# A change to a kernel

A Trainium2 kernel in raw Bass. Each change is traced through the code before it is run; then its result is given, and at the end why.

## The inputs

From the reference program:

~~~python
D_MODEL = 1024
BATCH = 1
SEQ = 256
DEPTH = 2
GRID_W = 64
CTX_LEN = 256
D_MIX = D_MODEL
HEAD_DIM = 64
ATT_W = D_MIX // 2
N_HEADS = ATT_W // HEAD_DIM
N_KV_HEADS = 2
GQA_GROUP = N_HEADS // N_KV_HEADS
KV_W = N_KV_HEADS * HEAD_DIM
CONV_W = D_MIX // 4
FOUR_W = D_MIX - ATT_W - CONV_W
FOUR_HEADS = 4
FOUR_HEAD_DIM = FOUR_W // FOUR_HEADS
CONV_K = 31
WINDOW = 128
BLOCK = 128
ROPE_BASE = 10000.0
EPS = 1e-6
NEG_INF = -1e30
SPLITS = (ATT_W, KV_W, KV_W, ATT_W, CONV_W, CONV_W, CONV_W, FOUR_W, FOUR_W)
IN_W = ATT_W + 2 * KV_W + ATT_W + 3 * CONV_W + 2 * FOUR_W
DEPTH_2 = 1
ROPE_THETA = 10000.0
RMS_EPS = 1e-6
Q_BLOCK = 128
A_HEADS = 8
A_KV_HEADS = 2
IDX_HEADS = 4
IDX_DIM = 64
TOPK_MAX = 256
B_PATTERNS = ((128, 1), (512, 4), (2048, 16))
B_N_GROUPS = 3
B_HEADS = 8
MEM_LEN = 256
M_HEADS = 4
M_HEAD_DIM = 128
BRANCH_WIDTH = 512
N_BRANCHES = 3
MOE_GROUPS = 4
EXPERTS_PER_GROUP = 4
N_EXPERTS = 16
MOE_TOPK = 2
EXPERT_HIDDEN = 512
IN_WIDTH = 6212
def setup_inputs(seed=0):
    out = dict(first_inputs(seed))
    for name, value in second_inputs(seed + 1).items():
        if name != "x":
            out[name + "_2"] = value
    return out
def setup_inputs(seed=0):
    import zlib
    import numpy as np
    out = dict(_drawn_inputs(seed))
    spreads = {}
    factors = {'attn_sink': 8.0,
     'conv_b': 3.333,
     'conv_ln_g': 4.75,
     'conv_ln_b': 3.989,
     'b_four': 4.503,
     'g_mem_2': 8.0,
     'b_gate_2': 2.725,
     'b_group_2': 29.84,
     'b_sub_2': 43.792,
     'g_final_2': 7.774,
     'g_ffn_2': 6.942}
    for name, (base, spread) in spreads.items():
        noise = np.random.default_rng([zlib.crc32(name.encode()), seed]).standard_normal(out[name].shape)
        drawn = base * np.exp(spread * noise) if base else spread * noise
        out[name] = jnp.asarray(drawn.astype(out[name].dtype))
    for name, factor in factors.items():
        out[name] = (out[name] * factor).astype(out[name].dtype)
    return out
~~~

## The kernel

This version passes the check below. Parts that the changes do not touch are left out, as marked.

~~~python
from contextlib import ExitStack
import numpy as np
import concourse.bass as bass
from concourse import mybir
ALU = mybir.AluOpType
ACT = mybir.ActivationFunctionType
AX = mybir.AxisListType
F32 = mybir.dt.float32
P = 128
D = 1024
KT = D // P
SEQ = 256
TT = SEQ // P
DEPTH = 2
HEADS, KVH, HD = 8, 2, 64
# ... lines 16 to 22 left out
CB, CA, KK, VV, QQ, FU, GA, GC, GF = 0, 2, 4, 5, 6, 10, 12, 16, 18
IN1 = 20
AQ, AK, IQ, IK, BQ, BK, AV, BV = 0, 4, 5, 7, 8, 20, 35, 36
MQ = (32, 33, 34, 48)
IN2 = 49
MK, MV = IN2, IN2 + 4
ROPED2 = list(range(32))
AT = {t: t for t in ROPED2} | {MQ[i]: 32 + i for i in range(4)} | {MK + i: (37, 39, 36, 38)[i] for i in range(4)}
ADA = 24
ROPED1 = [KK, QQ, QQ + 1, QQ + 2, QQ + 3]
FIRST1 = [CB, CB + 1, CA, CA + 1, *ROPED1, GF, VV, FU, FU + 1, GF + 1]
TILES1 = [t for t in FIRST1 if t not in (VV, FU, FU + 1)]
GATES = IN1 - len(FIRST1)
FIRST_PAIRED = (4 + FIRST1.index(KK)) // 2
# ... lines 37 to 54 left out
def fill_of(layer, what, x):
    n = ADA_BLOCKS + len(FILLS[0]) * layer + FILLS[layer].index((what, x))
    if layer:
        return n, n % 2, n - 1
    bank = 1 if what == "ada" or x == GATES - 1 else 0
    before = [fill_of(0, *f)[0] for f in FILLS[0][:n - ADA_BLOCKS] if (f[0] == "ada") == bank]
    return n, bank, before[-1] + 1 if before else ADA_BLOCKS - 1 + bank
NORM_ORDER = (((0, 1),), ((0,), (1,)))
PAIRED = ((KK, QQ), (QQ + 1, QQ + 2), (QQ + 3, GF))
# ... lines 64 to 76 stand in the diff
FIRST_V = (4 + 14 + 4 * 8 + 6 + 2 * (KT + 2) + IN1 + BV) // 2
PADDED = N_HEAD_BLOCKS + N_HEAD_BLOCKS % 2
UNIT = 2
SLOTS = 6
BASE = PADDED // UNIT
PAIR_UNITS = 12
PAIRS = N_EXP // 2
N_UNITS = BASE + PAIRS * PAIR_UNITS
# ... lines 85 to 113 left out
for _name, _w in [("cos", 256), ("sin", 256), ("dft0", 256), ("dft1", 256), ("bc", 128), ("bs", 128),
# ... lines 115 to 125 left out
def constants():
# ... lines 127 to 141 left out
    def rope(c, table, half, pos_of):
        d = i % 32
        freq = f(10000.0) ** (-np.arange(half, dtype=f) / f(half))
        ang = (pos_of[d // half][:, tok].astype(f) * freq[d % half][:, None]).astype(f)
        c[:, slice(*table["cos"])] = np.cos(ang)
        c[:, slice(*table["sin"])] = np.sin(ang) * np.where(i % HD < 32, -1, 1)[:, None]
# ... lines 148 to 170 left out
def build(nc, w_stream, ada_in, x_in, mem_in, cols_in, wfour_in, wsmall_in, c0_in, c1_in, c2_in, slots_in, mv_kept, mem_kept, slots, rows, out):
    ctx = ExitStack()
    with ctx:
        def sb(name, shape):
            return ctx.enter_context(nc.sbuf_tensor(name, shape, F32))
        def sem(name):
            return ctx.enter_context(nc.semaphore(name))
        ring = sb("ring", [P, SLOTS, UNIT, KT * P])
        X = sb("X", [P, 2, KT, SEQ])
        H = sb("H", [P, 2, KT, SEQ])
        PR = sb("PR", [P, 2 * IN1, SEQ])
        UN = sb("UN", [P, 4352])
        Y = sb("Y", [P, 16, SEQ])
        NB = sb("NB", [P, 2048])
        RS, RI, SA = (NB[:, n:n + 512] for n in (0, 512, 1024))
        RT = NB[:, 1536:2048].rearrange("p (b n) -> p b n", b=2)
# ... lines 187 to 196 left out
        SQ = sb("SQ", [P, 2, 512])
# ... lines 198 to 202 left out
        MORE = sb("MORE", [P, 2048])
# ... lines 204 to 240 left out
        E1 = PR.rearrange("p t n -> p (t n)")
# ... lines 242 to 253 left out
        YG = [Y.rearrange("p t n -> p (t n)")[:, q * D:(q + 1) * D] for q in range(4)]
# ... lines 255 to 262 left out
        T_IN = Y.rearrange("p t n -> p (t n)").rearrange("p (q k n) -> p q k n", q=4, k=4)
        T_IN = [T_IN[:, q, :, :] for q in range(4)]
        T_OUT = SP[:, 4 * 772:].rearrange("p (q k n) -> p q k n", q=3, k=4)
        T_OUT = [FT, *(T_OUT[:, q, :, :] for q in range(3))]
        V_T = [SP[:, 3072 * g:3072 * (g + 1)].rearrange("p (q k n) -> p q k n", q=3, k=4) for g in range(2)]
        V_T = [[x[:, q, :, :] for q in range(3)] for x in V_T]
        V_T.append([x.rearrange("p (k n) -> p k n", k=4) for x in (MORE[:, 0:1024], MORE[:, 1024:2048], X1[:, 1024:2048])])
        V_S = H[:, 1, :, :].rearrange("p k n -> p (k n)").rearrange("p (q k n) -> p q k n", q=4, k=4)
# ... lines 271 to 276 stand in the diff
        for whole, tiles in ((RO, (("logits", 20), ("place", 16), ("weight1", 16), ("weight2", 16), ("d", 5), ("e", 5), ("gap", 4),
                                   ("group", 4), ("is_top_g", 4), ("count_g", 4), ("top_g", 1), ("sum", 1))),
                             (UN[:, 4096:4352], (("is_top", 16), ("count", 16), ("first", 16), ("rest", 16), ("second", 16),
                                                 ("both", 16), ("top_1", 4), ("top_2", 4), ("w1", 1), ("w2", 1)))):
            n = 0
            for name, w in tiles:
                RF[name] = whole[:, n:n + TT * w].rearrange("p (t n) -> p t n", t=TT)
                n += TT * w
        lin = [ctx.enter_context(nc.psum_tensor(f"lin{i}", [P, 512], F32)) for i in range(2)]
        aux = [ctx.enter_context(nc.psum_tensor(f"aux{i}", [P, 512], F32)) for i in range(2)]
        sc = ctx.enter_context(nc.psum_tensor("sc", [P, 2, 1024], F32))
        Y1, X0, H1 = (x.rearrange("p k n -> p (k n)") for x in (Y, X[:, 0, :, :], H[:, 1, :, :]))
        ASIDE = {
            0: UN[:, 0:2048], 1: UN[:, 2048:4096], 2: SP[:, 0:2048], 3: SP[:, 2048:4096], 4: SP[:, 4096:6144],
            5: E1[:, 6144:8192], 6: E1[:, 8192:10240], 7: CW[:, 0:2048], 8: CW[:, 2048:4096], 9: MORE[:, 0:2048], 10: X1[:, 0:2048],
            11: Y1[:, 0:2048], 12: Y1[:, 2048:4096], 19: H1[:, 0:2048], 20: NB[:, 0:2048], 21: X0[:, 0:2048]}
        SPLIT = (SQ.rearrange("p b n -> p (b n)"), E1[:, 3584:4608])
        split_in = sem("split_in")
        aside_in = {n: sem(f"aside_in{n}") for n in ASIDE}
        ADA0 = [x.rearrange("p (k n) -> p k n", n=512) for x in (
            Y1[:, 0:2048], Y1[:, 2048:4096], *(E1[:, a:a + 2048] for a in range(0, 10240, 2048)), MORE[:, 0:2048])]
# ... lines 298 to 301 left out
        unit_in = [sem(f"unit_in{i}") for i in range(SLOTS)]
        unit_free = sem("unit_free")
        def place_of(n):
# ... lines 305 to 309 left out
            slot = (BASE + place - RING_AT) % SLOTS
            return ring[:, slot, :, :].rearrange("p b n -> p (b n)"), unit_in[slot], len(range(slot, BASE, SLOTS)) + n // PLACES + 1
# ... lines 312 to 318 left out
        aux_ready, aux_taken = sem("aux_ready"), sem("aux_taken")
        scores_ready, scores_taken = sem("scores_ready"), sem("scores_taken")
# ... lines 321 to 328 left out
        weights_mixed, tokens_mixed, half_in = (sem(n) for n in ("weights_mixed", "tokens_mixed", "half_in"))
        quarter_made, quarter_read, quarter_added = (sem(n) for n in ("quarter_made", "quarter_read", "quarter_added"))
# ... lines 331 to 358 left out
        def t1(name):
            return cb[:, slice(*C1[name])]
        def t2(name):
            return cb[:, slice(*C2[name])]
        def in_banks(n):
            return sc[:, n % 2, 0:SEQ], aux[n % 2][:, 0:SEQ], sc[:, (n + 1) % 2, 512:512 + SEQ]
        def out_banks(p):
            return lin[p % 2][:, 0:SEQ], sc[:, p % 2, 0:SEQ], sc[:, p % 2, 512:512 + SEQ]
        def out_at(p, product):
            x = p % 2
            return 14 * (p // 2) + {1: 1 + x, 5: 3 + x, 2: 5 + x, 6: 7 + x, 7: 9 + x, 3: 11 + x, 4: 13 + x}[product]
        def out_final(t):
# ... lines 371 to 376 stand in the diff
        def g_at(c, x, product):
            return G_PART + 14 * c + {1: 1, 2: 3, 6: 5, 5: 7, 7: 9, 3: 11, 4: 13}[product] + x
        def g_read(c, x, product):
            return G_READ + 10 * c + {1: 1, 6: 3, 5: 5, 7: 7, 4: 9}[product] + x
        def g_added(c, x, product):
            return G_ADDED + 6 * c + {2: 1, 5: 3, 3: 5}[product] + x
        def gate_unit(c, x):
            return FIRST_GATE + 2 * c + x + 3 * (c // 2)
# ... lines 385 to 387 left out
        def GT(t, b):
            n = 3 * t + b
            return H[:, 1, 2 + n, :] if n < 6 else Y[:, 6 + n, :] if n < EARLY else PR[:, n, :]
        def item(q, ks, mask, vs, bank, scale, sink=None, to=None, qs=None):
            return dict(qs=qs or [q], ks=ks, mask=mask, vs=vs, bank=bank, scale=scale, sink=sink, to=to,
                        w=sum(k.shape[-1] for k in ks))
        HALVES = [slice(0, HD), slice(HD, P)]
        def layer_items(layer):
            found = []
            for s in range(2 if layer == 0 else 1):
                for j in range(4):
                    for t in range(TT):
                        c = slice(t * P, (t + 1) * P)
                        for g, rows in enumerate(HALVES):
                            if s == 0:
                                ks, mask, chunks = [P1[rows, KK, :, :].rearrange("p s n -> p (s n)")], t1(f"band{t}"), range(4)
                            else:
                                ks, mask, chunks = [P1[rows, KK, 1, :]], t1("band0")[:, 256:512], (2, 3)
# ... lines 406 to 409 left out
        def branch_a():
            return [item(PR[rows, AT[AQ] + j, t * P:(t + 1) * P], [PR[rows, AT[AK], 0:P * (t + 1)]], MA[:, t, 0:P * (t + 1)],
                         [AVT[:, x, rows] for x in range(t + 1)], (rows, slice(0, P)), HD ** -0.5,
                         to=Y[:, j, t * P:(t + 1) * P])
# ... lines 414 to 416 left out
        def branch_b():
            return [item(None, [PR[rows, AT[BK] + 4 * g + j, t * P if g else 0:(t + 1) * P if g else SEQ] for g in range(3)],
                         t2(f"dil{t}"),
# ... lines 420 to 424 left out
        def branch_m():
            return [item(PR[:, AT[MQ[h]], t * P:(t + 1) * P], [PR[:, AT[MK + h], :]], t2("zero"),
                         [MVT[:, x, h * P:(h + 1) * P] for x in range(TT)], (slice(0, P), slice(t * P, (t + 1) * P)), P ** -0.5,
                         to=Y[:, 8 + h, :])
# ... lines 429 to 436 left out
        IDX_TURN = first["abm"]
# ... lines 438 to 449 left out
        block = ctx.enter_context(nc.Block())
        @block.tensor
        def _(pe):
# ... lines 453 to 462 left out
            def aux_bank(key=None):
                n = at["aux"]
                if n >= 2:
                    pe.wait_ge(aux_taken, n - 1)
# ... lines 467 to 488 left out
            def product(dst, rhs, wait_k=None, order=range(KT)):
# ... lines 490 to 497 left out
            def unit_of_pair():
                u = at["block"] // UNIT
                at["block"] += UNIT
                at["owed"], at["open"] = at["owed"] + at["open"], 0
                pe.wait_ge(unit_in[u % SLOTS], 16 * (u // SLOTS + 1))
                return ring[:, u % SLOTS, :, :]
            def quarter(dst, left, right, start=True):
                for i in range(4):
                    m = mm(dst, left[:, i * P:(i + 1) * P], right[:, i, :], start=start and i == 0, stop=i == 3, skip_group_check=True)
                    if i < 3:
                        frees(m)
                return m
            def paired_in(n):
                w, (s1, s2, s4) = unit_of_pair(), S_IN[n]
                lo, hi = LO_HI
                t1, t3, t2, t4 = T_IN
# ... lines 514 to 537 left out
            def paired_out(first_p):
                couple = (first_p, first_p + 1)
                hi, lo = LO_HI
                t1, t3, t2, t4 = T_OUT
# ... lines 542 to 785 left out
            for layer in range(DEPTH):
                L = f"l{layer}"
                ns = 2 if layer == 0 else 1
                for t in TILES1[4:] if layer == 0 else TILES1:
# ... lines 790 to 796 left out
                    if layer == 0 and t == GF:
                        pe.wait_ge(consts_in, 3 * 16)
                        for l in range(DEPTH):
                            if l == 0:
                                pe.wait_ge(quarter_added, 3 * (len(PAIRED) - 1))
                                mm(sc[:, l, 512:1024], t1("bc"), wfour[:, l, :, :], start=True, stop=True).then_inc(four_ready, 1)
                            mm(lin_bank(("four", l))[:, :], t1("bs"), wfour[:, l, :, :], start=True, stop=True).then_inc(lin_ready, 1)
                            if l == 1:
                                pe.wait_ge(quarter_added, 3 * len(PAIRED))
                                mm(sc[:, l, 512:1024], t1("bc"), wfour[:, l, :, :], start=True, stop=True).then_inc(four_ready, 1)
# ... lines 807 to 816 left out
                for s in range(ns):
                    bank = lin_bank((L, "dft", s))
                    for f in range(2):
                        for t in range(TT):
                            m = mm(bank[:, f * 256:(f + 1) * 256], FT[:, s * TT + t, f * P:(f + 1) * P], t1(f"dft{t}"), start=t == 0, stop=t == 1)
# ... lines 822 to 838 left out
                for t in range(2):
                    m = mm(bank[:, 0:n], t0("ones_c"), SQ[:, t, 0:n], start=t == 0, stop=t == 1)
# ... lines 841 to 853 left out
            HB = H[:, 0].rearrange("p k (i two) -> p two k i", two=TT)
            def sixteenth(dst, left, right, start=True):
                for i in range(4):
                    m = mm(dst, left[:, i, :], right[:, i, :], start=start and i == 0, stop=i == 3, skip_group_check=True)
                    if i < 3:
                        frees(m)
                return m
            def paired_values(g):
                lo, hi = (unit_of_weights() for _ in range(2))
                s1, s3, s2, s4 = (V_S[:, q, :, :] for q in range(4))
# ... lines 864 to 870 stand in the diff
                    pe.wait_ge(quarter_added, V_ADDED + 3 * (g - 1))
                sixteenth(alpha, HB[:, 0, 0:4, :], lo[:, :, 0:SEQ]).then_inc(quarter_made, 1)
                sixteenth(beta, HB[:, 0, 4:8, :], hi[:, :, 0:SEQ]).then_inc(quarter_made, 1)
                pe.wait_ge(quarter_read, V_READ + 5 * g + 1)
                pe.wait_ge(tokens_mixed, V_TOKENS + 4)
                pe.wait_ge(weights_mixed, V_WEIGHTS + 4 * g + 3)
                sixteenth(alpha, s2, t2, start=False).then_inc(quarter_made, 1)
                sixteenth(gamma, s1, t1).then_inc(quarter_made, 1)
                pe.wait_ge(quarter_read, V_READ + 5 * g + 2)
                sixteenth(alpha, s3, lo[:, :, SEQ:512], start=False).then_inc(quarter_made, 1)
                pe.wait_ge(quarter_read, V_READ + 5 * g + 3)
                sixteenth(gamma, s4, hi[:, :, SEQ:512], start=False).then_inc(quarter_made, 1)
                pe.wait_ge(quarter_read, V_READ + 5 * g + 4)
# ... lines 884 to 893 stand in the diff
                        (lambda k: pe.wait_ge(normed["mix"], k + 1)) if t == 0 else None).then_inc(lin_ready, 1)
                if t == AV + 13:
                    pe.wait_ge(quarter_read, V_READ + 5 * 3)
                    pe.wait_ge(quarter_added, V_ADDED + 3 * 3)
                    turn_tile(("in2", AV), turn["in2", AV], 0, TT)
                if t == BQ:
                    bank = aux_bank("iw")
                    pe.wait_ge(iw_in, 1)
# ... lines 902 to 904 left out
                if t == BQ + 2:
                    pe.wait_ge(roped, 5 * DEPTH + 8)
                    pe.wait_ge(key_doubled, 1)
                    for tt in range(TT):
                        s, w = IDX_TURN + tt, P * (tt + 1)
                        pe.wait_ge(scores_taken, s - 1)
                        for h in range(4):
                            r = slice(h % 2 * HD, h % 2 * HD + HD)
                            a = h % 2 * 512 + h // 2 * w
                            m = mm(sc[:, s % 2, a:a + w], PR[r, AT[IQ] + h // 2, tt * P:(tt + 1) * P],
                                   PR[r, AT[IK], 0:w], start=True, stop=True, skip_group_check=True)
                        m.then_inc(scores_ready, 1)
            pe.wait_ge(roped, 5 * DEPTH + len(ROPED2))
            pe.wait_ge(mv_in, 16)
            pe.wait_ge(aux_taken, turn["turn", ("in2", AV)] + 1)
            pe.wait_ge(idx_mask, 1)
            def paired_gates(c):
                lo, hi = LO_HI
                h11, h12 = H[:, 0, 0:4, 0:P], H[:, 0, 0:4, P:SEQ]
                h21, h22 = H[:, 0, 4:8, 0:P], H[:, 0, 4:8, P:SEQ]
                t1, t3, t2, t4 = (G_T[:, q, :, :] for q in range(4))
                w = {}
                for x in range(2):
                    assert at["block"] // UNIT == gate_unit(c, x)
                    w[x] = unit_of_pair()
                    if c == 0 and x == 0:
                        pe.wait_ge(scores_taken, scored_first["abm"] + len(STAGES["abm"]))
                        pe.wait_ge(fill_taken, GATES_FROM + EARLY)
                        pe.wait_ge(lin_taken, at["lin"])
                    if c:
                        pe.wait_ge(quarter_added, g_added(c - 1, x, 3))
                    if c >= 2:
                        pe.wait_ge(quarter_read, g_read(c - 2, x, 4))
                    quarter(g_banks(c, x)[0], w[x][:, 0, lo], h11).then_inc(quarter_made, 1)
                for x in range(2):
                    quarter(g_banks(c, x)[1], w[x][:, 0, hi], h21).then_inc(quarter_made, 1)
                for x in range(2):
                    pe.wait_ge(quarter_read, g_read(c, x, 1))
                    pe.wait_ge(tokens_mixed, G_TOKENS + 3)
                    pe.wait_ge(weights_mixed, G_WEIGHTS + 8 * c + 3 * (x + 1))
                    quarter(g_banks(c, x)[0], G_S[x][1], t2, start=False).then_inc(quarter_made, 1)
                for x in range(2):
                    if c:
                        pe.wait_ge(quarter_read, g_read(c - 1, x, 4))
                    quarter(g_banks(c, x)[2], G_S[x][0], t1).then_inc(quarter_made, 1)
                for x in range(2):
                    pe.wait_ge(quarter_read, g_read(c, x, 6))
                    quarter(g_banks(c, x)[0], w[x][:, 1, lo], t3, start=False).then_inc(quarter_made, 1)
                for x in range(2):
                    pe.wait_ge(quarter_read, g_read(c, x, 5))
                    pe.wait_ge(weights_mixed, G_WEIGHTS + 8 * c + 7 + x)
                    quarter(g_banks(c, x)[2], G_S[x][2], h22, start=False).then_inc(quarter_made, 1)
                for x in range(2):
                    pe.wait_ge(quarter_read, g_read(c, x, 7))
                    pe.wait_ge(tokens_mixed, G_TOKENS + 4)
                    quarter(g_banks(c, x)[0], w[x][:, 1, hi], t4, start=False).then_inc(quarter_made, 1)
                at["owed"] += 2
            def early_gate(i):
                if i in GATE_STEPS:
                    n = GATES_FROM + GATE_STEPS.index(i)
                    pe.wait_ge(fill_taken, n - 1)
                    product(sc[:, n % 2, 512:512 + SEQ], lambda k: H[:, 0, k, :]).then_inc(fill_ready, 1)
# ... lines 967 to 1210 left out
        def _(act):
# ... lines 1212 to 1219 left out
            def half_turned(bank):
                n = ropes[0]
                ropes[0] += 1
                if n >= 2:
                    act.wait_ge(roped, n - 1)
                for q in range(4):
                    r = q ^ 1
                    to = RT[32 * q:32 * q + 32, n % 2, :]
                    if len(bank.shape) == 3:
                        ins = fn(to.rearrange("p (two i) -> p two i", two=TT), bank[32 * r:32 * r + 32, :, :], ACT.Copy)
                    else:
                        ins = fn(to, bank[32 * r:32 * r + 32, 0:SEQ], ACT.Copy)
                return ins
# ... lines 1233 to 1254 left out
            def attention(name, between):
# ... lines 1256 to 1258 left out
                for p in range(n_pairs + lag + 1):
                    between(2 * p)
                    for x in range(2):
# ... lines 1262 to 1269 left out
                        if p < n_pairs:
                            it, g = items[2 * p + x], first[name] + 2 * p + x
                            act.wait_ge(bias_ready, g + 1)
                            lo = 1
                            if it["sink"] is not None:
                                sinks += 1
                                act.wait_ge(sink_in, sinks)
                                lo = 0
# ... lines 1278 to 1357 left out
            for layer in range(DEPTH):
# ... lines 1359 to 1373 left out
                for t in TILES1[2:] if layer == 1 else TILES1:
# ... lines 1375 to 1392 left out
                    if layer == 0 and t == GF:
                        for l in range(DEPTH):
                            act.wait_ge(four_ready, l + 1)
                            fn(WF[:, l, 0, :, :].rearrange("p f n -> p (f n)"), sc[:, l, 512:1024], ACT.Copy).then_inc(four_taken, 1)
                            fn(WF[:, l, 1, :, :].rearrange("p f n -> p (f n)"), take()[:, :], ACT.Copy).then_inc(lin_taken, 1)
                    if layer == 0 and t in (CA, CA + 1):
                        act.wait_ge(open_ready, t - CA + 1)
                        fn(P1[:, t, 0:2, :], sc[:, t - CA, 0:512], ACT.Copy).then_inc(open_taken, 1)
# ... lines 1401 to 1438 left out
            for k in range(KT):
                act.wait_ge(aux_taken, turn["l1", "out", k] + 1)
                if k >= 2:
                    act.wait_ge(sq_added, (KT - 1) * at["sq"] + max(1, k - 2))
                elif k == 0:
                    act.wait_ge(sq_added, (KT - 1) * at["sq"])
                fn(SQ[:, k % 2, 0:SEQ], X[:, 0, k, :], ACT.Square, scale=GG[:, 1, k:k + 1])
                fn(SQ[:, k % 2, SEQ:512], X[:, 0, k, :], ACT.Square).then_inc(sq_ready, 1)
# ... lines 1447 to 1451 left out
            for t in range(IN2):
                if t == AV:
                    fn(SQ[:, 0, 0:SEQ], take()[:, 0:SEQ], ACT.Copy).then_inc(lin_taken, 1)
                elif BV <= t < BV + 12:
                    if t % 4 == 0:
# ... lines 1457 to 1459 left out
                        act.wait_ge(quarter_made, V_PART + 7 * g + 1)
                        fn(BVT[:, 0, f0], alpha, ACT.Copy).then_inc(quarter_read, 1)
                        act.wait_ge(quarter_made, V_PART + 7 * g + 3)
                        fn(BVT[:, 0, f1], alpha, ACT.Copy).then_inc(quarter_read, 1)
                        act.wait_ge(quarter_made, V_PART + 7 * g + 4)
                        if g >= 2:
                            act.wait_ge(quarter_added, V_ADDED + 3 * (g - 2) + 2)
                        fn(V_Z[:, g % 2, :], gamma, ACT.Copy).then_inc(quarter_read, 1)
                        act.wait_ge(quarter_made, V_PART + 7 * g + 5)
# ... lines 1469 to 1474 stand in the diff
                        bank, to = by_parity(bank), to.rearrange("p (two i) -> p two i", two=TT)
                    ins = fn(to[0:HD] if t == IK else to, bank[0:HD] if t == IK else bank, ACT.Copy)
                    if t == IK:
                        fn(IWT, bank[HD:HD + 4], ACT.Copy).then_inc(iw_in, 1)
                    if t in ROPED2:
                        ins = half_turned(bank)
                    ins.then_inc(lin_taken, 1)
                    if t == BQ:
                        act.wait_ge(roped, 5 * DEPTH + IK + 1)
                        fn(PR[HD:P, AT[IK], :], PR[0:HD, AT[IK], :], ACT.Copy).then_inc(key_doubled, 1)
            def early_gate(i):
                if i in GATE_STEPS:
                    n = GATES_FROM + GATE_STEPS.index(i)
                    act.wait_ge(fill_ready, n + 1)
                    fn(GT(*divmod(n - GATES_FROM, 3)), sc[:, n % 2, 512:512 + SEQ], ACT.Copy).then_inc(fill_taken, 1)
# ... lines 1490 to 1494 left out
            for c, pairs in enumerate(GATES_LATE):
# ... lines 1496 to 1505 left out
                for x in range(2):
                    act.wait_ge(quarter_made, g_at(c, x, 5))
                    if c:
                        act.wait_ge(quarter_added, g_added(c - 1, x, 5))
# ... lines 1510 to 1519 left out
                for x in range(2):
                    act.wait_ge(quarter_added, g_added(c, x, 3))
# ... lines 1522 to 1525 left out
            for k in range(KT):
                act.wait_ge(aux_taken, turn["out2", k] + 1)
                if k >= 2:
                    act.wait_ge(sq_added, (KT - 1) * at["sq"] + max(1, k - 2))
                fn(SQ[:, k % 2, 0:SEQ], X[:, 0, k, :], ACT.Square).then_inc(sq_ready, 1)
# ... lines 1531 to 1533 left out
            fn(RV[:, 0, :], sc[:, 1, 0:TT], ACT.Sqrt, bias=col("eps")).then_inc(ffn_root, 1)
            warm_up(ACT.Exp)
            act.wait_ge(ffn_scale, 1)
            for tt in range(TT):
                act.wait_ge(tk_ready, tt + 1)
                fn(TK[:, tt, :], sc[:, tt, :], ACT.Copy, scale=RV[:, 1, tt:tt + 1]).then_inc(tk_in, 1)
# ... lines 1540 to 1553 left out
            def experts(i, last=False):
# ... lines 1555 to 1559 left out
                fn(HT.rearrange("p k n -> p (k n)"), aux[0][:, :], ACT.Copy).then_inc(e_hid_in, 1)
# ... lines 1561 to 1585 left out
        def _(pool):
# ... lines 1587 to 1607 left out
            for name in ("l0", "l1"):
# ... lines 1609 to 1613 left out
                if name == "l0":
                    for n in range(4):
                        if n == 2:
                            pool.wait_ge(tokens_mixed, 8)
# ... lines 1618 to 1644 left out
        def _(dve):
# ... lines 1646 to 1659 left out
            def add_squares(ks, ns, total=SA):
                for k in ks:
# ... lines 1662 to 1668 left out
                    v.tensor_tensor(total[:, c], total[:, c] if k > 1 else SQ[:, 0, c], SQ[:, k % 2, c], ALU.add).then_inc(sq_added, 1)
# ... lines 1670 to 1684 left out
            def modulation(chunk):
# ... lines 1686 to 1690 left out
                ins.then_inc(aux_taken, 1)
                dve.wait_ge(aux_taken, at["aux"])
            def modulation_of(b):
# ... lines 1694 to 1698 left out
                v.tensor_tensor(MOD[:, 0, shift, :], bank[:, 0:2, :], wide("b_ada0", 2 * b), ALU.add)
                v.tensor_tensor(MOD[:, 0, scale, :], bank[:, 2:4, :], wide("b_ada0", KT + 2 * b), ALU.add).then_inc(aux_taken, 1)
                dve.wait_ge(aux_taken, at["aux"])
                v.scalar_tensor_tensor(out=GS[:, 2 * b:2 * b + 2, :], in0=MOD[:, 0, scale, :], scalar=1.0,
                                       in1=wide("norm_g0", 2 * b), op0=ALU.add, op1=ALU.mult).then_inc(mod_ready, 1)
                dve.wait_ge(mod_ready, b + 1)
            def gains(layer):
                for s in range(2):
# ... lines 1707 to 1716 stand in the diff
                rt, y = RT[0:x.shape[0], b, :], x
                if halves:
                    rt, y = (z.rearrange("p (two i) -> p two i", two=TT) for z in (rt, x))
                    cos, sin = by_parity(cos), by_parity(sin)
                step(v.tensor_tensor(rt, rt, sin, ALU.mult))
                n = step(v.tensor_tensor(y, y, cos, ALU.mult))
                after(n)
                v.tensor_tensor(x, x, RT[0:x.shape[0], b, :], ALU.add).then_inc(roped, 1)
            def attention(name, between=lambda i: None):
                items, lag = STAGES[name], LAG[name]
                n_pairs = len(items) // 2
                def scaled(p):
# ... lines 1729 to 1733 left out
                    for x, g in enumerate((g0, g0 + 1)):
# ... lines 1735 to 1738 left out
                def read(p):
                    for i in (2 * p, 2 * p + 1):
# ... lines 1741 to 1746 left out
                        most = SK[:, it["sink"]:it["sink"] + 1] if it["sink"] is not None else -3e38
                        v.tensor_tensor_reduce(out=buf[:, 1:1 + w], in0=sc[:, s % 2, 0:w], in1=it["mask"], scale=1.0,
                                               scalar=most, op0=ALU.add, op1=ALU.max, accum_out=st[:, 0:1]).then_inc(scores_taken, 1)
                        dve.wait_ge(scores_taken, s + 1)
                        v.tensor_scalar(st[:, 1:2], st[:, 0:1], -it["scale"], None, ALU.mult).then_inc(bias_ready, 1)
                for p in range(n_pairs + lag + 2):
# ... lines 1753 to 1756 left out
                    for q in valued(name, p - 1, n_pairs, lag):
                        it = items[2 * q]
                        v.tensor_copy(it["to"], take()[:, 0:it["to"].shape[-1]]).then_inc(aux_taken, 1)
# ... lines 1760 to 1766 left out
            for layer in range(DEPTH):
# ... lines 1768 to 1770 left out
                if layer == 0:
# ... lines 1772 to 1800 left out
                    v.tensor_tensor(T_IN[0], H[:, 1, 0:4, :], H[:, 0, 0:4, :], ALU.subtract).then_inc(tokens_mixed, 1)
                    dve.wait_ge(tokens_mixed, 1)
                    v.tensor_tensor(T_IN[1], H[:, 1, 4:8, :], H[:, 1, 0:4, :], ALU.subtract).then_inc(tokens_mixed, 1)
                    v.tensor_tensor(T_IN[2], H[:, 1, 4:8, :], T_IN[0], ALU.subtract).then_inc(tokens_mixed, 1)
                    dve.wait_ge(tokens_mixed, 3)
# ... lines 1806 to 1870 left out
                for t in range(2):
# ... lines 1872 to 1876 left out
                    v.tensor_tensor(y[:, :, SEQ - 1:NYQ:-1], y[:, :, 1:NYQ], odd, ALU.subtract).then_inc(four_odd, 1)
                    dve.wait_ge(four_odd, 2 * layer + t + 1)
                    v.tensor_tensor(y[:, :, 1:NYQ], y[:, :, 1:NYQ], odd, ALU.add).then_inc(aux_taken, 1)
# ... lines 1880 to 1885 left out
                def between(p):
# ... lines 1887 to 1893 left out
                    if layer == 0 and p == n_pairs + 2:
                        dve.wait_ge(gated, 4)
                        v.tensor_tensor(T_OUT[0], YB[:, 4:8, 1, :], YB[:, 4:8, 0, :], ALU.subtract).then_inc(tokens_mixed, 1)
# ... lines 1897 to 1904 left out
                dve.wait_ge(aux_taken, at["aux"])
                for n_gate in range(4, KT):
                    gate_by(n_gate)
                if layer == 0:
                    dve.wait_ge(gated, KT)
                    dve.wait_ge(tokens_mixed, 5)
                    v.tensor_tensor(T_OUT[2], YB[:, 0:4, 1, :], T_OUT[0], ALU.subtract).then_inc(tokens_mixed, 1)
                    v.tensor_tensor(T_OUT[1], YB[:, 0:4, 1, :], YB[:, 4:8, 1, :], ALU.subtract).then_inc(tokens_mixed, 1)
                    dve.wait_ge(tokens_mixed, 6)
                    v.tensor_tensor(T_OUT[3], YB[:, 0:4, 0, :], T_OUT[2], ALU.subtract).then_inc(tokens_mixed, 1)
                    def joined(p, product, bank, s, t, before=None):
                        dve.wait_ge(quarter_made, OUT_PART + out_at(p, product))
                        if before:
                            dve.wait_ge(quarter_read, OUT_READ + out_at(p, before))
# ... lines 1919 to 1944 left out
                    dve.wait_ge(quarter_read, OUT_READ + out_at(3, 4))
                else:
                    for t in range(KT):
                        bank = take((L, "out", t))
                        v.scalar_tensor_tensor(out=X[:, 0, t, :], in0=bank[:, 0:SEQ], scalar=MOD[:, layer, 2 * KT + t, 0:1],
                                               in1=X[:, 0, t, :], op0=ALU.mult, op1=ALU.add).then_inc(aux_taken, 1)
                        add_squares([t - 1], 2)
                    add_squares([KT - 1], 2)
            dve.wait_ge(aux_taken, at["aux"])
            for name, c, dst, gain in (("mix", slice(0, SEQ), H[:, 0], GG[:, 2, :]),
                                       ("fin1", slice(SEQ, 512), X[:, 0], col("final_g", 0, KT))):
                dve.wait_ge(lin_taken, turn[name] + 1)
                after(step(v.reciprocal(RI[:, c], RS[:, c])))
                for k in range(KT):
# ... lines 1959 to 1973 stand in the diff
                            dve.wait_ge(unit_in[u % SLOTS], 16 * (u // SLOTS + 1))
                        t1, t2, t4 = V_T[g]
                        v.tensor_tensor(t1, lo[:, :, SEQ:512], lo[:, :, 0:SEQ], ALU.subtract).then_inc(weights_mixed, 1)
                        dve.wait_ge(weights_mixed, V_WEIGHTS + 4 * g + 1)
                        v.tensor_tensor(t2, hi[:, :, SEQ:512], t1, ALU.subtract).then_inc(weights_mixed, 1)
                        v.tensor_tensor(lo[:, :, SEQ:512], hi[:, :, SEQ:512], lo[:, :, SEQ:512], ALU.subtract).then_inc(weights_mixed, 1)
                        dve.wait_ge(weights_mixed, V_WEIGHTS + 4 * g + 3)
                        v.tensor_tensor(t4, hi[:, :, 0:SEQ], t2, ALU.subtract).then_inc(weights_mixed, 1)
                    HB = H[:, 0].rearrange("p k (i two) -> p two k i", two=TT)
                    a11, a12, a21, a22 = (HB[:, tt, k:k + 4, :] for tt in range(TT) for k in (0, 4))
                    s1, s3, s2, s4 = (V_S[:, q, :, :] for q in range(4))
                    dve.wait_ge(keys_taken, 2 * DEPTH)
                    dve.wait_ge(normed["mix"], KT)
                    v.tensor_tensor(s1, a21, a22, ALU.add).then_inc(tokens_mixed, 1)
                    v.tensor_tensor(s3, a11, a21, ALU.subtract).then_inc(tokens_mixed, 1)
                    dve.wait_ge(tokens_mixed, V_TOKENS + 2)
                    v.tensor_tensor(s2, s1, a11, ALU.subtract).then_inc(tokens_mixed, 1)
                    dve.wait_ge(tokens_mixed, V_TOKENS + 3)
                    v.tensor_tensor(s4, a12, s2, ALU.subtract).then_inc(tokens_mixed, 1)
                if t == BV:
                    mixed_values(0)
                if BV <= t < BV + 12 and t % 4 == 0:
# ... lines 1996 to 1998 left out
                    dve.wait_ge(quarter_made, V_PART + 7 * g + 2)
                    dve.wait_ge(quarter_read, V_READ + 5 * g + 1)
                    v.tensor_tensor(BVT[:, 0, f0], BVT[:, 0, f0], beta, ALU.add).then_inc(quarter_added, 1)
                    if g < 2:
                        mixed_values(g + 1)
                    dve.wait_ge(quarter_read, V_READ + 5 * g + 4)
                    v.tensor_tensor(BVT[:, 1, f1], BVT[:, 1, f1], V_Z[:, g % 2, :], ALU.add).then_inc(quarter_added, 1)
                    dve.wait_ge(quarter_made, V_PART + 7 * g + 6)
                    v.tensor_tensor(BVT[:, 0, f1], BVT[:, 0, f1], gamma, ALU.add).then_inc(quarter_added, 1)
                    if g == 1:
                        g1, g3, g2, g4 = (G_T[:, q, :, :] for q in range(4))
                        h11, h12, h21, h22 = (H[:, 0, k:k + 4, a:a + P] for k in (0, 4) for a in (0, P))
                        v.tensor_tensor(g1, h12, h11, ALU.subtract).then_inc(tokens_mixed, 1)
                        v.tensor_tensor(g3, h22, h12, ALU.subtract).then_inc(tokens_mixed, 1)
                        dve.wait_ge(tokens_mixed, G_TOKENS + 1)
                        v.tensor_tensor(g2, h22, g1, ALU.subtract).then_inc(tokens_mixed, 1)
                        dve.wait_ge(tokens_mixed, G_TOKENS + 3)
                        v.tensor_tensor(g4, h21, g2, ALU.subtract).then_inc(tokens_mixed, 1)
                if t == BQ - 1:
                    v.tensor_copy(IW[:, :, 0:4], take("iw")[:, 0:8].rearrange("p (t n) -> p t n", t=TT)).then_inc(aux_taken, 1)
                    dve.wait_ge(aux_taken, at["aux"])
                if t == BQ + 1:
                    rounds = []
                    for tt in range(TT):
# ... lines 2023 to 2029 left out
                        ins.then_inc(scores_taken, 1)
                        dve.wait_ge(scores_taken, s + 1)
# ... lines 2032 to 2050 left out
            def mixed_gate(c, x, step):
                u, (lo, hi) = gate_unit(c, x), LO_HI
                w, (s1, s2, s4) = ring[:, u % SLOTS, :, :], G_S[x]
                if step == 0:
                    dve.wait_ge(unit_in[u % SLOTS], 16 * (u // SLOTS + 1))
                    if c:
                        dve.wait_ge(quarter_made, g_at(c - 1, x, 5))
                    v.tensor_tensor(s1, w[:, 1, lo], w[:, 1, hi], ALU.add).then_inc(weights_mixed, 1)
                elif step == 1:
                    v.tensor_tensor(w[:, 1, lo], w[:, 0, lo], w[:, 1, lo], ALU.subtract).then_inc(weights_mixed, 1)
                else:
                    dve.wait_ge(weights_mixed, G_WEIGHTS + 8 * c + 3 * x + 1)
# ... lines 2063 to 2076 left out
            def joined_gates(c, then):
                pairs = GATES_LATE[c]
                for x in range(2):
                    to = halves_of(pairs[x][0])[0]
# ... lines 2081 to 2083 left out
                for x in range(2):
                    to = halves_of(pairs[x][1])[1]
# ... lines 2086 to 2090 left out
                for x in range(2):
                    to = halves_of(pairs[x][0])[1]
# ... lines 2093 to 2312 left out
def kernel(**inputs):
# ... lines 2314 to 2317 left out
    halves = np.concatenate([np.arange(16) + n for n in (0, 32, 16, 48)])
    turned = np.concatenate([halves + HD * h for h in range(HEADS)])
# ... lines 2320 to 2369 left out
    for name, key in (("g_mix", "g_mix_2"), ("g_mem", "g_mem_2"), ("g_ffn", "g_ffn_2"), ("b_gate", "b_gate_2")):
# ... lines 2371 to 2407 left out
~~~

## The check

Each version is built for the chip and then run in the instruction-level simulator with its race detector on. The run must end, and the outputs must be finite and agree with the reference within bounds. A version can fail by a data race, a semaphore race, a deadlock, NaN or inf, wrong values, a read of memory that it has not written, or a refusal by the build. The simulator fills memory that was never written with NaN and refuses most reads of bytes that still belong to an earlier tile.

## Change 1, to the kernel above

~~~diff
--- before.py
+++ after.py
@@ -64,13 +64,17 @@
 QUARTER = 4 * P
 LO_HI = (slice(0, QUARTER), slice(QUARTER, 2 * QUARTER))
 FINAL = (0, 2, 1, 3, 4, 6, 5, 7)
-OUT_PART, V_PART = 7 * 3, 7 * 7
-OUT_READ, V_READ = 5 * 3, 5 * 3 + 7 * 4
-V_ADDED, V_WEIGHTS, V_TOKENS = 3 * 3, 4 * 7, 4 * 2
+OUT_PART, B_PART = 7 * 3, 7 * 7
+OUT_READ, B_READ = 5 * 3, 5 * 3 + 7 * 4
+B_ADDED, B_WEIGHTS, V_TOKENS = 3 * 3, 4 * 7, 4 * 2
+COUPLES = (BQ + 8, BK + 2, BK + 8)
+V_PART, V_READ = B_PART + 14 * len(COUPLES), B_READ + 10 * len(COUPLES)
+V_ADDED, V_WEIGHTS = B_ADDED + 6 * len(COUPLES), B_WEIGHTS + 8 * len(COUPLES)
 G_PART, G_READ, G_ADDED = V_PART + 7 * 3, V_READ + 5 * 3, V_ADDED + 3 * 3
 G_WEIGHTS, G_TOKENS = V_WEIGHTS + 4 * 3, V_TOKENS + 4
 GATES_LATE = (((8, 9), (10, 11)), ((12, 13), (14, 15)), ((16, 17), (18, 19)), ((20, 21), (22, 23)))
 MIX_ORDER = (6, 7, 4, 5, 0, 1, 2, 3)
+FIRST_IN2 = (4 + 14 + 4 * 8 + 6 + 2 * (KT + 2) + IN1) // 2
 N_HEAD_BLOCKS = DEPTH * (ADA + IN1 + KT) - 4 * ADA_BLOCKS + IN2 + 8 + ADA + 12 + KT
 FIRST_OUT = (4 + len(FIRST1) + sum(n if what == "gate" else 4 * n for what, _, _, n in SEQUENCE if what == "ada") + GATES) // 2
 FIRST_GATE = (4 + 14 + 4 * 8 + 6 + 2 * (KT + 2) + IN1 + IN2 + EARLY + 1) // 2
@@ -271,6 +275,11 @@
         G_S = [MORE[:, 512 * q:512 * (q + 1)] for q in range(4)] + [X1[:, 1024:1536], X1[:, 1536:2048]]
         G_S = [G_S[0:3], G_S[3:6]]
         G_T = NB.rearrange("p (q k n) -> p q k n", q=4, k=4)
+        Y_ALL = Y.rearrange("p t n -> p (t n)")
+        B_T = [[Y_ALL[:, 512 * (3 * x + q):512 * (3 * x + q + 1)] for q in range(3)] for x in range(2)]
+        B_T = [B_T, [[MORE[:, 512 * q:512 * (q + 1)] for q in range(3)],
+                     [MORE[:, 1536:2048], *(Y_ALL[:, a:a + 512] for a in (3072, 3584))]]]
+        B_Z = SQ[:, 0, 0:SEQ].rearrange("p (x n) -> p x n", x=2)
         G_Z = SQ[:, 0, 0:SEQ].rearrange("p (x n) -> p x n", x=2)
         V_Z = SQ[:, 1, :].rearrange("p (b n) -> p b n", b=2)
         RF = {}
@@ -371,6 +380,17 @@
             return out_at(t // 2, 4 if t % 2 else 3)
         def v_banks(g):
             return sc[:, g % 2, 0:SEQ], sc[:, g % 2, 512:512 + SEQ], aux[g % 2][:, 0:SEQ]
+        def b_banks(c, x):
+            a, b = 512 * (c % 2), 512 * ((c + 1) % 2)
+            return sc[:, x, a:a + P], aux[x][:, 0:P], sc[:, x, b:b + P]
+        def b_at(c, x, product):
+            return B_PART + 14 * c + {1: 1, 2: 3, 6: 5, 5: 7, 7: 9, 3: 11, 4: 13}[product] + x
+        def b_read(c, x, product):
+            return B_READ + 10 * c + {1: 1, 6: 3, 5: 5, 7: 7, 4: 9}[product] + x
+        def b_added(c, x, product):
+            return B_ADDED + 6 * c + {2: 1, 5: 3, 3: 5}[product] + x
+        def b_tiles(c, x):
+            return [[PR[:, AT[COUPLES[c] + 2 * x + f], tt * P:(tt + 1) * P] for tt in range(TT)] for f in range(2)]
         def g_banks(c, x):
             a, b = 512 * (c % 2), 512 * ((c + 1) % 2)
             return sc[:, x, a:a + P], lin[x][:, 0:P], sc[:, x, b:b + P]
@@ -864,7 +884,8 @@
                 t1, t2, t4 = V_T[g]
                 alpha, beta, gamma = v_banks(g)
                 if g < 2:
-                    pe.wait_ge(scores_taken, IDX_TURN + TT)
+                    pe.wait_ge(quarter_read, V_READ)
+                    pe.wait_ge(quarter_added, V_ADDED)
                     pe.wait_ge(aux_taken, at["aux"])
                 else:
                     pe.wait_ge(quarter_read, V_READ + 5 * (g - 1))
@@ -884,10 +905,49 @@
                 pe.wait_ge(weights_mixed, V_WEIGHTS + 4 * g + 4)
                 sixteenth(alpha, HB[:, 1, 4:8, :], t4, start=False).then_inc(quarter_made, 1)
                 at["owed"] += 2
+            def paired_queries(c):
+                lo, hi = LO_HI
+                s1, s3, s2, s4 = (V_S[:, q, :, :] for q in range(4))
+                w = {}
+                for x in range(2):
+                    assert at["block"] // UNIT == FIRST_IN2 + COUPLES[c] // 2 + x
+                    w[x] = unit_of_pair()
+                    if c == 0 and x == 0:
+                        pe.wait_ge(scores_taken, IDX_TURN + TT)
+                        pe.wait_ge(aux_taken, at["aux"])
+                    if c:
+                        pe.wait_ge(quarter_added, b_added(c - 1, x, 3))
+                    quarter(b_banks(c, x)[0], w[x][:, 0, lo], HB[:, 0, 0:4, :]).then_inc(quarter_made, 1)
+                for x in range(2):
+                    quarter(b_banks(c, x)[1], w[x][:, 0, hi], HB[:, 0, 4:8, :]).then_inc(quarter_made, 1)
+                for x in range(2):
+                    pe.wait_ge(quarter_read, b_read(c, x, 1))
+                    pe.wait_ge(tokens_mixed, V_TOKENS + 4)
+                    pe.wait_ge(weights_mixed, B_WEIGHTS + 8 * c + 4 * x + 3)
+                    quarter(b_banks(c, x)[0], B_T[c % 2][x][1], s2, start=False).then_inc(quarter_made, 1)
+                for x in range(2):
+                    if c:
+                        pe.wait_ge(quarter_read, b_read(c - 1, x, 4))
+                    quarter(b_banks(c, x)[2], B_T[c % 2][x][0], s1).then_inc(quarter_made, 1)
+                for x in range(2):
+                    pe.wait_ge(quarter_read, b_read(c, x, 6))
+                    quarter(b_banks(c, x)[0], w[x][:, 1, lo], s3, start=False).then_inc(quarter_made, 1)
+                for x in range(2):
+                    pe.wait_ge(quarter_read, b_read(c, x, 5))
+                    quarter(b_banks(c, x)[2], w[x][:, 1, hi], s4, start=False).then_inc(quarter_made, 1)
+                for x in range(2):
+                    pe.wait_ge(quarter_read, b_read(c, x, 7))
+                    pe.wait_ge(weights_mixed, B_WEIGHTS + 8 * c + 4 * x + 4)
+                    quarter(b_banks(c, x)[0], B_T[c % 2][x][2], HB[:, 1, 4:8, :], start=False).then_inc(quarter_made, 1)
+                at["owed"] += 2
             for t in range(IN2):
                 if BV <= t < BV + 12:
                     if (t - BV) % 4 == 0:
                         paired_values((t - BV) // 4)
+                    continue
+                if t in COUPLES:
+                    paired_queries(COUPLES.index(t))
+                if any(a <= t < a + 4 for a in COUPLES):
                     continue
                 bank = lin_bank(("in2", t))
                 product(bank[:, 0:SEQ], lambda k: H[:, 0, k, :],
@@ -1469,6 +1529,33 @@
                         fn(BVT[:, 1, f1], alpha, ACT.Copy).then_inc(quarter_read, 1)
                         act.wait_ge(quarter_made, V_PART + 7 * g + 7)
                         fn(BVT[:, 1, f0], alpha, ACT.Copy).then_inc(quarter_read, 1)
+                elif t in COUPLES:
+                    c = COUPLES.index(t)
+                    for x in range(2):
+                        act.wait_ge(quarter_made, b_at(c, x, 1))
+                        fn(b_tiles(c, x)[0][0], b_banks(c, x)[0], ACT.Copy).then_inc(quarter_read, 1)
+                    for x in range(2):
+                        act.wait_ge(quarter_made, b_at(c, x, 6))
+                        fn(b_tiles(c, x)[1][0], b_banks(c, x)[0], ACT.Copy).then_inc(quarter_read, 1)
+                    for x in range(2):
+                        act.wait_ge(quarter_made, b_at(c, x, 5))
+                        if c:
+                            act.wait_ge(quarter_added, b_added(c - 1, x, 5))
+                        fn(B_Z[:, x, :], b_banks(c, x)[2], ACT.Copy).then_inc(quarter_read, 1)
+                    for x in range(2):
+                        act.wait_ge(quarter_made, b_at(c, x, 7))
+                        fn(b_tiles(c, x)[1][1], b_banks(c, x)[0], ACT.Copy).then_inc(quarter_read, 1)
+                    for x in range(2):
+                        act.wait_ge(quarter_made, b_at(c, x, 4))
+                        fn(b_tiles(c, x)[0][1], b_banks(c, x)[0], ACT.Copy).then_inc(quarter_read, 1)
+                    for x in range(2):
+                        act.wait_ge(quarter_added, b_added(c, x, 3))
+                        half_turned(PR[:, AT[t + 2 * x + 1], :]).then_inc(half_in, 1)
+                    for x in range(2):
+                        act.wait_ge(quarter_read, b_read(c, x, 4))
+                        half_turned(PR[:, AT[t + 2 * x], :]).then_inc(half_in, 1)
+                elif any(a < t < a + 4 for a in COUPLES):
+                    continue
                 else:
                     bank, to = take()[:, 0:SEQ], PR[:, AT[t], :]
                     if BQ <= t < BK + 12:
@@ -1707,10 +1794,12 @@
                     v.scalar_tensor_tensor(out=GS[:, :, s], in0=MOD[:, layer, KT:2 * KT, s], scalar=1.0,
                                            in1=col(f"norm_g{layer}", 0, KT), op0=ALU.add, op1=ALU.mult).then_inc(gains_ready, 1)
             ropes = [0]
-            def rope(key, x, cos, sin, halves=False):
+            def rope(key, x, cos, sin, halves=False, turned=None):
                 b = ropes[0] % 2
                 ropes[0] += 1
-                if key is None:
+                if turned is not None:
+                    dve.wait_ge(half_in, turned)
+                elif key is None:
                     dve.wait_ge(half_in, ropes[0])
                 else:
                     dve.wait_ge(lin_taken, turn[key] + 1)
@@ -1959,15 +2048,52 @@
                     v.scalar_tensor_tensor(out=dst[:, k, :], in0=X[:, 0, k, :], scalar=gain[:, k:k + 1], in1=RI[:, c],
                                            op0=ALU.mult, op1=ALU.mult).then_inc(normed[name], 1)
             dve.wait_ge(normed["fin1"], KT)
+            def mixed_queries(c, x):
+                u, (lo, hi), (t1, t2, t4) = FIRST_IN2 + COUPLES[c] // 2 + x, LO_HI, B_T[c % 2][x]
+                w, n = ring[:, u % SLOTS, :, :], B_WEIGHTS + 8 * c + 4 * x
+                dve.wait_ge(unit_in[u % SLOTS], 16 * (u // SLOTS + 1))
+                v.tensor_tensor(t1, w[:, 1, lo], w[:, 0, lo], ALU.subtract).then_inc(weights_mixed, 1)
+                v.tensor_tensor(w[:, 1, lo], w[:, 1, hi], w[:, 1, lo], ALU.subtract).then_inc(weights_mixed, 1)
+                dve.wait_ge(weights_mixed, n + 1)
+                v.tensor_tensor(t2, w[:, 1, hi], t1, ALU.subtract).then_inc(weights_mixed, 1)
+                dve.wait_ge(weights_mixed, n + 3)
+                v.tensor_tensor(t4, w[:, 0, hi], t2, ALU.subtract).then_inc(weights_mixed, 1)
             for t in range(IN2):
-                if t in ROPED2:
+                if t == COUPLES[0] - 2:
+                    mixed_queries(0, 0)
+                    mixed_queries(0, 1)
+                if t in COUPLES:
+                    c = COUPLES.index(t)
+                    for x in range(2):
+                        to = b_tiles(c, x)[0][0]
+                        dve.wait_ge(quarter_made, b_at(c, x, 2))
+                        dve.wait_ge(quarter_read, b_read(c, x, 1))
+                        v.tensor_tensor(to, to, b_banks(c, x)[1], ALU.add).then_inc(quarter_added, 1)
+                    if c + 1 < len(COUPLES):
+                        mixed_queries(c + 1, 0)
+                    for x in range(2):
+                        to = b_tiles(c, x)[1][1]
+                        dve.wait_ge(quarter_read, b_read(c, x, 7))
+                        v.tensor_tensor(to, to, B_Z[:, x, :], ALU.add).then_inc(quarter_added, 1)
+                    for x in range(2):
+                        to = b_tiles(c, x)[1][0]
+                        dve.wait_ge(quarter_made, b_at(c, x, 3))
+                        dve.wait_ge(quarter_read, b_read(c, x, 6))
+                        v.tensor_tensor(to, to, b_banks(c, x)[2], ALU.add).then_inc(quarter_added, 1)
+                    for n, tile in enumerate((t + 1, t + 3, t, t + 2)):
+                        rope(None, PR[:, AT[tile], :], t2("cos"), t2("sin"), True, turned=len(ROPED1) + 4 * c + n + 1)
+                        if n == 1 and c + 1 < len(COUPLES):
+                            mixed_queries(c + 1, 1)
+                elif any(a < t < a + 4 for a in COUPLES):
+                    pass
+                elif t in ROPED2:
                     if t == 0:
                         dve.wait_ge(c2_in_s, 16)
                     rows = HD if t == IK else P
                     rope(("in2", t), PR[0:rows, AT[t], :], t2("cos")[0:rows], t2("sin")[0:rows], BQ <= t)
                 elif t == AV + 13:
                     v.tensor_copy(AVT[:, :, :], take(("turn", ("in2", AV)))[:, 0:SEQ].rearrange("p (t n) -> p t n", t=TT)).then_inc(aux_taken, 1)
-                if t == BK:
+                if t == IQ:
                     def mixed_values(g):
                         lo, hi = (ring[:, u % SLOTS, :, :].rearrange("p b (k n) -> p (b k) n", n=512) for u in (FIRST_V + 2 * g, FIRST_V + 2 * g + 1))
                         for u in (FIRST_V + 2 * g, FIRST_V + 2 * g + 1):
~~~

### Trace

1. The hunks, in the diff's order.
 - Constants: B_* bases are put where V_* stood. COUPLES and FIRST_IN2 are added, and the V_* bases move up by 14, 10, 6 and 8 per couple.
 - Buffers: B_T in Y and MORE; B_Z on SQ[:,0,0:256].
 - Helpers: b_banks (sc, aux), b_at, b_read, b_added, b_tiles (PR).
 - PE: paired_values waits on V_READ and V_ADDED instead of scores_taken; paired_queries is new; the tile loop skips couple tiles.
 - Act: a couple branch that copies, then half-turns from PR with half_in.
 - DVE: rope gains `turned`; mixed_queries and the joining are new; the mixed_values definition and V_S sums move from t == BK to t == IQ.

2. Tile and unit numbers. With BQ=8 and BK=20, COUPLES = (16, 22, 28), covering tiles 16–19, 22–25 and 28–31. FIRST_IN2 = (4+14+32+6+20+20)/2 = 48, and FIRST_V = 132/2 = 66 = 48 + 18, so the two agree. Couple units are 56, 57; 59, 60; 62, 63. At t=16 PE's block is 96+16 = 112, so the assert sees 56. All bases are even, so each unit holds whole tiles t+2x and t+2x+1.

3. Is the product right? Write w[:,0,lo]=B11, w[:,1,lo]=B12, w[:,0,hi]=B21, w[:,1,hi]=B22. mixed_queries forms t1=B12−B11, w[:,1,lo]=B22−B12, t2=B22−t1, t4=B21−t2, the formulas of mixed_values. PE makes p1, p2, p6 = t2·s2, p5 = t1·s1, p7 with s3, p3 = B22·s4 accumulated on p5, and p4 = t4·A22. Tile [0][0] gets p1+p2; [1][0] gets p1+p6 plus p5+p3; [1][1] gets p1+p6+p7+p5; [0][1] gets p1+p6+p7+p4. That matches the BVT joins, with left and right exchanged. HB takes tokens by parity, and the old copy stored BQ/BK tiles by parity through `by_parity(bank)`, so rope with halves=True sees the same layout.

4. Semaphore counts, c=0.
 - quarter_made in PE order: p1 gives +1,2; p2 +3,4; p6 +5,6; p5 +7,8; p7 +9,10; p3 +11,12; p4 +13,14. This is b_at.
 - quarter_read in Act order: 1, 6, 5, 7, 4, two each: b_read.
 - quarter_added on DVE: 2, 5, 3: b_added.
 - weights_mixed: four per (c,x), and calls come as (0,0),(0,1),(1,0),(1,1),(2,0),(2,1), so n = base+8c+4x holds.
 - Totals are 42, 30, 18 and 24, equal to the V_* shifts.

5. PSUM. Alpha is sc[:,x] at half c%2, gamma the other half, beta aux[x]: six separate banks. At c=1 alpha lies on c=0's gamma bank and waits b_added(0,x,3), its DVE reader. Gamma lies on c=0's alpha bank and waits b_read(0,x,4), its last Act reader. Beta's reader added +1/+2 earlier, covered by the same b_added wait. Each start=False follows a read wait: p6 on read 1, p7 on read 6, p4 on read 7, p3 on read 5. The Trainium skill's PSUM page says first_mm clears a whole bank per quadrant; each bank has one open group, so no other group loses its bits. c=0 waits scores_taken and aux_taken. paired_values waits all couple reads and additions before touching sc and aux. Closed.

6. Do the weights race? The in-place write of w[:,1,lo] follows t1's read of it on DVE with no wait between. This is write after read, not read after write. mixed_gate also writes w[:,1,lo] in step 1 after step 0 reads it, though what is issued between its calls is left out. The skill's PSUM page says the queue is strict FIFO, and its Vector page that the next operation starts only when the pipe has emptied (held or drained). The read of t1 by t2 has `n + 1`, the read of t2 by t4 has `n + 3`. PE uses t2 after +3, the changed w[:,1,lo] after the same wait, and t4 after +4. The slot is freed only by later PE matmuls, after those waits, so DVE has finished with it.

7. Can the early unit waits deadlock? SLOTS is 6. At t=14 DVE wants 56, 57, which need 50, 51 released (tiles 4–7). At c=0 it wants 59, 60, needing 53, 54 (tiles 10–13), released before or during couple 0. At c=1 it wants 62, 63, needing 56, 57, which PE releases in tile 20. PE's couple 1 comes after these and DVE has already waited on its p2. No cycle.

8. B_T lifetimes. Couple 2 reuses B_T[0]. mixed_queries(2,0) comes after DVE waits b_at(1,1,2), which PE reaches after all of couple 0's products; PE completes matmuls in order. B_T[1] occupies all of MORE and Y 3072:4096; V_T[2] in MORE is written after BV+4 and its V waits, later than couple 1. B_T[0] covers Y 0:3072 without overlap: 512·(3x+q) ends at 3072. The last printed earlier use of Y is layer 1's out input, and DVE's own X updates depend on it. The index-selection scratch is left out.

9. B_Z. Couple c's Act copy waits b_added(c−1,x,5), the DVE read of the old value. Act's AV copy into SQ[:,0] at t=35 comes after Act waited b_added(2,x,3), which follows the reads.

10. Rope. Act half-turns t+1, t+3, t, t+2, and DVE ropes the same order. Layer 0 left half_in at 5, and `len(ROPED1) + 4 * c + n + 1` starts at 6. Tile t+1 waits its last addition (b_added 3; p5 was +3, earlier). Tile t waits b_read 4, and its p2 addition precedes the awaited p3 addition. half_turned's `roped >= n-1` still guards RT, since both engines count in one order and DVE places mixed_queries(c+1,1) after two ropes without needing Act. Total ropes remain 32, so PE's final roped wait is met.

11. The moved sums. At t=5 DVE writes V_S in H[:,1] after keys_taken 2·DEPTH and normed["mix"] KT, the same guards as before. GT's early gates use H[:,1] only in the later attention. PE's tokens wait V_TOKENS+4 is unchanged and G_TOKENS follows. No printed line between uses H[:,1].

12. Other order. take() on Act skips couples just as PE issues no lin bank there; the turns are keyed. The hooks at t = 8, 10 and 48 are not couple tiles. Operands are legal: the DVE additions have one PSUM input, and matmul operands are SBUF.

13. Weighing. No fault is found in the printed lines. The riskiest access is B_T in Y and MORE during the index rounds, whose scratch is left out; on printed lines its reuse is closed by `dve.wait_ge(quarter_made, b_at(c, x, 2))`. The next risk is the in-place w[:,1,lo], closed for PE by `4 * x + 3`. A pass is expected.

Verdict before the run: it passes the check (chance of passing: 77 in 100).

### Result

The version passed the check. It also gave the right result on a Trainium2 chip.

## Why change 1 passed

A near version deadlocked:

~~~text
DeadlockException: Deadlock detected!
simulate(): machine quiescent with 24 timeline(s) still parked — deadlock:
  core 0 I-1968: parked on SemWait { wait: SyncWait { sync_type: semaphore, id: 185, ant_name: Some("quarter_read"), wait_mode: sem_ge_imm, wait_value: Some(54), wait_reg: None }, receive_overhead_ns: 12 }
  core 0 I-5534: parked on SemWait { wait: SyncWait { sync_type: semaphore, id: 174, ant_name: Some("roped"), wait_mode: sem_ge_imm, wait_value: Some(30), wait_reg: None }, receive_overhead_ns: 8 }
[cut]
~~~

From that version to this one:

~~~diff
--- before.py
+++ after.py
@@ -2082,5 +2082,5 @@
                         v.tensor_tensor(to, to, b_banks(c, x)[2], ALU.add).then_inc(quarter_added, 1)
                     for n, tile in enumerate((t + 1, t + 3, t, t + 2)):
-                        rope(None, PR[:, AT[tile], :], t2("cos"), t2("sin"), True, turned=2 * len(PAIRED) + 4 * c + n + 1)
+                        rope(None, PR[:, AT[tile], :], t2("cos"), t2("sin"), True, turned=len(ROPED1) + 4 * c + n + 1)
                         if n == 1 and c + 1 < len(COUPLES):
                             mixed_queries(c + 1, 1)
~~~

The easiest break is the count in `turned`. `half_in` rises once per rope of a paired layer 0 projection. `PAIRED` holds six tiles, but `GF` is not in `ROPED1`, so layer 0 leaves 5, not 6. `turned=len(ROPED1) + 4 * c + n + 1` therefore asks couple 0 for 6 to 9, the values its four `half_turned(...)` calls give.

The near version asked for 7 to 10. Ten needs couple 1's first increment. On Act that increment comes after tiles 20 and 21, and it also needs DVE's couple 1 additions.

The message fits. The ropes are 10 for the layers, 16 for tiles 0 to 15 and 4 for couple 0. Act's half-turn of tile 21 is its call 31, counted from 0, and waits `roped` 30, which is couple 0's fourth rope. DVE stops at 29. `quarter_read` 54 is `b_read(1, 0, 1)` = 43 + 10 + 1, PE waiting for Act's first couple 1 copy. Which engine owns each instruction id is likely, not printed.

The rule comes from the code: an absolute semaphore count must be one that the increments actually issued reach without the waiter's own later work. For the other risks, PSUM reuse follows `b_added` and `b_read`, and `B_T[0]` is refilled only after `b_at(1, x, 2)`.

The trace in hindsight. The forecast was right. Step 10 decided it: layer 0 leaves 5, and couple 0 starts at 6, in the order of Act's half-turns.

Step 6 is false in "the next operation starts only when the pipe has emptied": the Vector page says an operation that is not held starts earlier. The explicit waits carry the step for `t2`, `t4` and PE's uses.

Step 11 is false in "No printed line between uses H[:,1]": `paired_queries(0)` at tile 16 reads `V_S`, which is H[:,1], after its `V_TOKENS + 4` wait.

Step 7's slot release and step 8's earlier uses of Y and MORE rested partly on left-out lines. The pass settles those doubts for the simulator; the chip run gave the right result.

To carry over. When a change starts counting an existing semaphore from a computed base, recount which instructions really incremented it: a list such as `PAIRED` may hold a member that never does.
